# A change to a kernel

A Trainium2 kernel in Tile. Each change is traced through the code before it is run; then its result is given, and at the end why.

## The inputs

From the reference program:

~~~python
D_MODEL = 1024
BATCH = 1
SEQ = 512
DEPTH = 1
MEM_LEN = 256
EPS = 1e-6
BRANCH_WIDTH = 512
N_BRANCH = 3
A_WIDTH = BRANCH_WIDTH
A_HEADS = 8
A_HEAD_DIM = A_WIDTH // A_HEADS
A_CONV = 4
RG_C = 8.0
B_HEADS = 4
B_DK = BRANCH_WIDTH // B_HEADS
B_DV = BRANCH_WIDTH // B_HEADS
B_CONV = 4
B_CHUNK = 64
C_WIDTH = BRANCH_WIDTH
C_GROUP = 16
C_GROUPS = C_WIDTH // C_GROUP
C_STATE = 64
X_HEADS = 4
X_HEAD_DIM = D_MODEL // X_HEADS
D_FF = 3 * D_MODEL
FFN_CONV = 3
IN_SPLITS = (A_WIDTH, A_WIDTH,
             B_HEADS * B_DK, B_HEADS * B_DK,
             B_HEADS * B_DV, B_HEADS * B_DV,
             B_HEADS, B_HEADS,
             C_WIDTH,
             N_BRANCH * D_MODEL)
D_IN = sum(IN_SPLITS)
kernel_name = "hybrid_rglru_deltanet_s5_block"
~~~

The reference program's inputs, by name, type and shape:

~~~text
x: float32 [1, 512, 1024]
mem: float32 [1, 256, 1024]
mix_norm: float32 [1, 1024]
w_in: float32 [1, 1024, 6664]
b_gate: float32 [1, 3072]
a_conv_w: float32 [1, 4, 512]
a_conv_b: float32 [1, 512]
a_w_r: float32 [1, 8, 64, 64]
a_b_r: float32 [1, 512]
a_w_i: float32 [1, 8, 64, 64]
a_b_i: float32 [1, 512]
a_lam: float32 [1, 512]
b_conv_w: float32 [1, 4, 1536]
b_a_log: float32 [1, 4]
b_dt_bias: float32 [1, 4]
b_norm: float32 [1, 128]
c_lam_re: float32 [1, 32, 64]
c_lam_im: float32 [1, 32, 64]
c_log_dt: float32 [1, 32]
c_b_re: float32 [1, 32, 64, 16]
c_b_im: float32 [1, 32, 64, 16]
c_c_re: float32 [1, 32, 16, 64]
c_c_im: float32 [1, 32, 16, 64]
c_d: float32 [1, 512]
c_glu_w: float32 [1, 512, 512]
c_glu_b: float32 [1, 512]
w_branch: float32 [1, 3, 512, 1024]
w_out: float32 [1, 1024, 1024]
xa_norm: float32 [1, 1024]
mem_norm: float32 [1, 1024]
xa_w_q: float32 [1, 1024, 1024]
xa_w_kv: float32 [1, 1024, 2048]
xa_w_o: float32 [1, 1024, 1024]
ffn_norm: float32 [1, 1024]
ffn_w_up: float32 [1, 1024, 6144]
ffn_conv_w: float32 [1, 3, 6144]
ffn_conv_b: float32 [1, 6144]
ffn_w_down: float32 [1, 3072, 1024]
final_norm: float32 [1024]
~~~

## The kernel

This version passes the check below. Parts that the changes do not touch are left out, as marked.

~~~python
from contextlib import ExitStack
import numpy as np
import concourse.bass as bass
import concourse.tile as tile
from concourse import mybir
F32 = mybir.dt.float32
F32R = mybir.dt.float32r
AF = mybir.ActivationFunctionType
ALU = mybir.AluOpType
AX = mybir.AxisListType
EPS = 1e-6
GA_N = (2, 2, 0)
CH = 1.14
LV = 0.91
XW = 30.0
VW = 10.0
GW = 20.0
SPD = 30.0
NW = 20.0
MY = 8.0
RW = 9.69
IY = 1.6
VY = 2.41
RY = 2.6
M0 = 2.86
HY = 2.79
HRW = 4.0
TY = 2.4
NS, NP, WB = 18, 2, 3
WARM = 6
XA, GA, Q_, K_, V_, Z_ = 0, 4, 8, 12, 16, 20
# ... lines 32 to 64 left out
ORDER = weight_order()
class Layout:
    def __init__(self, items):
        self.off = {}
        n = 0
        for name, w in items:
            self.off[name] = (n, w)
            n += w
        self.n = n
PAR = Layout([
# ... lines 75 to 80 left out
CST = Layout([("ident", 128), ("ones", 128), ("triu", 128), ("pm", 128), ("nm", 128),
              ("q32", 64)])
class Kern:
    def __init__(self, ctx, tc, ap):
        self.tc, self.nc, self.ap = tc, tc.nc, ap
        self.sd = tc.nc.sync
        p = lambda name, bufs=1, **k: ctx.enter_context(tc.tile_pool(name=name, bufs=bufs, **k))
        self.cpool = p("const")
# ... lines 89 to 91 left out
        self.slots = p("slots", NS)
        self.tmp = p("tmp", 10)
        self.small = p("small", 2)
        self.ps = p("psm", 4, space=bass.MemoryType.PSUM)
# ... lines 96 to 102 left out
    def slot(self, name, dt=F32):
        return self.slots.tile([128, 2048], dt, tag="slot", name=name)
    def t512(self, name, dt=F32):
        return self.tmp.tile([128, 512], dt, tag="t", name=name)
    def psm(self, name):
        return self.ps.tile([128, 512], F32, tag="m", name=name)
    def psd(self, name):
        return self.pd.tile([128, 512], F32, tag="d", name=name)
    def par(self, name):
        o, w = PAR.off[name]
        return self.P[:, o:o + w]
    def cst(self, name):
        o, w = CST.off[name]
        return self.C[:, o:o + w]
    def act(self, out, in_, func=AF.Copy, **k):
        return self.nc.scalar.activation(out=out, in_=in_, func=func, **k)
    def tt(self, out, a, b, op, eng=None):
        return (eng or self.nc.vector).tensor_tensor(out=out, in0=a, in1=b, op=op)
    def ts(self, out, a, s1, s2=None, op0=ALU.mult, op1=None, eng=None):
        e = eng or self.nc.vector
        if op1 is None:
            return e.tensor_scalar(out=out, in0=a, scalar1=s1, scalar2=None, op0=op0)
        return e.tensor_scalar(out=out, in0=a, scalar1=s1, scalar2=s2, op0=op0, op1=op1)
    def stt(self, out, a, s, b, op0, op1):
        return self.nc.vector.scalar_tensor_tensor(out=out, in0=a, scalar=s, in1=b, op0=op0, op1=op1)
    def mm(self, out, lhsT, rhs, start, stop):
        return self.nc.tensor.matmul(out, lhsT=lhsT, rhs=rhs, start=start, stop=stop)
    def tr(self, out, in_):
        return self.nc.tensor.transpose(out, in_, self.cst("ident"))
    def start(self, g):
        e = [g, 0.0]
        self.gens.append(e)
        return e
    def pump(self, us):
        for e in list(self.gens):
            e[1] -= us
            while e[1] <= 0:
                try:
                    e[1] += next(e[0]) or 2.6
                except StopIteration:
                    self.gens.remove(e)
                    break
    def drain(self, e):
        while e in self.gens:
            self.pump(1.3)
    def mms(self, ps, ws, xs, first=True, last=True, pump=True):
        nk = len(ws)
        us = 0.216 * ps.shape[-1] / 512
# ... lines 151 to 160 left out
    def mms3(self, ps, w, e, x, first, last):
        p = self.passes([z[:, e * 128:(e + 1) * 128] for z in w], x)
        for q, (l, r) in enumerate(p):
            self.mm(ps, l, r, first and q == 0, last and q == 2)
    def w_dma(self, upto):
        while self.dma_i < min(upto, len(ORDER)):
            i = self.dma_i
            t = self.raw.tile([128, 1024], F32, tag="raw", name=f"raw{i}")
            self.nc.sync.dma_start(out=t, in_=self.ap["wts"][i])
            self.rawt[i] = t
            self.dma_i += 1
    def w_split(self, upto):
        while self.split_i < min(upto, len(ORDER)):
            i = self.split_i
            self.w_dma(i + 1)
            r = self.rawt.pop(i)
            h = self.whi.tile([128, 1024], F32R, tag="hi", name=f"whi{i}")
            l = self.wlo.tile([128, 1024], F32R, tag="lo", name=f"wlo{i}")
            self.act(h, r)
            self.tt(l, r, h, ALU.subtract)
            self.wt[i] = (h, l)
            self.split_i += 1
    def wnext(self, key, ahead=WB - 1):
        i = self.wi
        assert ORDER[i] == key, (ORDER[i], key)
        self.wi += 1
        self.w_split(i + 1 + ahead)
        self.w_dma(self.split_i + 1)
        return self.wt.pop(i)
    @staticmethod
    def passes(w, x):
        (wh, wl), (xh, xl) = w, x
        return [(wh, xh), (wh, xl), (wl, xh)]
    def group(self, keys, xs, n=512, late=1, pump=True, kouter=False):
        nk = len(xs)
        out = []
        ws = [self.wnext(k, ahead=max(0, WB - len(keys))) for k in keys] if len(keys) > 1 else None
# ... lines 198 to 206 left out
        return pss
    def split(self, hi, lo, src, scale=1.0):
        if isinstance(scale, float) and scale == 1.0:
            ins = self.act(hi, src)
            self.tt(lo, src, hi, ALU.subtract)
        else:
            ins = self.act(hi, src, scale=scale)
            self.stt(lo, src, scale, hi, ALU.mult, ALU.subtract)
        return ins
    def kx(self, name):
        t = [self.slot(f"{name}{i}") for i in range(2)]
        self.xs = t
        return [t[k // 4][:, (k % 4) * 512:(k % 4 + 1) * 512] for k in range(8)]
    def kslots(self, name, nk=8, n=512, dt=F32R):
        per = 2048 // n
        hs = [self.slot(f"{name}h{i}", dt) for i in range((nk + per - 1) // per)]
        ls = [self.slot(f"{name}l{i}", dt) for i in range((nk + per - 1) // per)]
        v = lambda s, k: s[k // per][:, (k % per) * n:(k % per + 1) * n]
        return [(v(hs, k), v(ls, k)) for k in range(nk)]
    def sumsq(self, acc, k, x, nk, n=512, apart=0, eng=None):
        s = acc if k == 0 else self.t512("sq")[:, :n]
        self.act(s, x, AF.Square)
        if k > 0 and k < nk - apart:
            self.tt(acc, acc, s, ALU.add, eng)
        return s
    def rstd(self, parts, n=512, bc=True, name="r", copy=True, pin=False):
        nt = n // 128
        ps = self.psd("ssp")
# ... lines 235 to 238 left out
        rt = self.small.tile([128, 4], F32, tag="rt", name="rt")
# ... lines 240 to 246 left out
    def bcast_rows(self, rt, name, copy=True):
# ... lines 248 to 252 left out
        ps = self.psd("rbp")
# ... lines 254 to 256 left out
        rb = self.small.tile([128, 512], F32, tag="rb", name="rb", bufs=1)
        self.act(rb[:, :nt * 128], ps[:, :nt * 128])
        return rb
    def run(self):
        nc = self.nc
        cp = self.cpool
        self.P = cp.tile([128, PAR.n], F32, name="par")
        self.C = cp.tile([128, CST.n], F32, name="cst")
        x = self.kx("x")
        self.eps = cp.tile([128, 1], F32, name="eps")
        xin = self.ap["xT"]
        w01 = [self.raw.tile([128, 1024], F32, tag="raw", name=f"raw{i}") for i in range(2)]
        for k in range(8):
# ... lines 270 to 272 left out
            if k % 2 == 0:
                for i in range(2):
                    c = slice(k * 128, k * 128 + 256)
                    nc.sync.dma_start(out=w01[i][:, c], in_=self.ap["wts"][i, :, c])
        self.dma_i = 2
        nc.sync.dma_start(out=self.C, in_=self.ap["cst"])
        z = self.t512("z")
        nc.vector.memset(z, 0.0)
        ps = self.psd("warm")
        for i in range(WARM):
            self.mm(ps[:, :256], z[:, :128], z[:, :256], True, True)
        nc.vector.memset(self.eps, EPS)
        self.pads = []
        for i in range(NP):
            t = cp.tile([128, 515], F32, name=f"pad{i}")
            nc.vector.memset(t[:, 0:3], 0.0)
            self.pads.append(t)
        self.padi = 0
        par5 = self.s5_params()
# ... lines 292 to 294 left out
        hl = [(self.whi.tile([128, 1024], F32R, tag="hi", name=f"whi{i}"),
               self.wlo.tile([128, 1024], F32R, tag="lo", name=f"wlo{i}")) for i in range(2)]
        for k in range(8):
            self.split(*xg[k], x[k], self.par("g_mix")[:, k:k + 1])
            if k % 2 == 0:
                c = slice(k * 128, k * 128 + 256)
                for i in range(2):
                    self.split(hl[i][0][:, c], hl[i][1][:, c], w01[i][:, c])
        self.wt = {0: hl[0], 1: hl[1]}
        self.split_i = 2
        for k in range(8):
            self.sumsq(acc, k, x[k], 8)
        pss = self.group([("uc", 0), ("uc", 1)], xg, kouter=True, pump=False)
        pss += self.group([("uc", 2)], xg, pump=False)
        rt, rb = self.rstd([acc])
        self.mixer(x, xg, rb, pss, par5)
    def conv(self, ps, taps, nt, bias, out, rb=None):
        t = self.pads[self.padi % NP]
        self.padi += 1
        if rb is None:
            self.act(t[:, 3:], ps)
        else:
            self.tt(t[:, 3:], ps, rb, ALU.mult)
        if bias is None:
            self.act(out, t[:, 3:], AF.Copy, scale=taps[:, nt - 1:nt])
        else:
            self.act(out, t[:, 3:], AF.Identity, scale=taps[:, nt - 1:nt], bias=bias)
        for j in range(nt - 1):
            o = 3 - (nt - 1) + j
            self.stt(out, t[:, o:o + 512], taps[:, j:j + 1], out, ALU.mult, ALU.add)
    def mixer(self, x, xg, rb, pss, par5):
        nc = self.nc
        cp = self.cpool
        bcw = self.par("b_cw")
        self.sub_done = self.dgates_done = self.s5_done = self.br0_done = self.z_done = False
        self.mg = None
        self.uperm = self.slot("uperm")
        def s5_delta():
            yield from par5
            yield from self.s5()
            self.s5_done = True
        self.start(s5_delta())
        for i in range(4):
            ps = pss[i] if i < 3 else self.group([("uc", i)], xg)[0]
            nrj = lambda a: a.rearrange("p (n r j) -> p n r j", r=2, j=4)
            self.tt(self.uperm[:, i * 512:(i + 1) * 512].rearrange("p (j r n) -> p n r j", r=2, j=4), nrj(ps), nrj(rb), ALU.mult)
        h = self.kslots("h")
        for k in range(8):
            tk = self.t512("ht")
            self.stt(tk, x[k], self.par("g_mix")[:, k:k + 1], rb, ALU.mult, ALU.mult)
            self.split(*h[k], tk)
        self.kraw, self.qraw, self.vraw = self.slot("kraw"), self.slot("qraw"), self.slot("vraw")
        def qkv_evac(ps, t, rb=None):
            dst, h = {K_: self.kraw, Q_: self.qraw, V_: self.vraw}[t // 4 * 4], t % 4
            a = self.t512("cv")
            w = t - Q_
            self.conv(ps, bcw[:, w * 4:w * 4 + 4], 4, None, a, rb)
            self.act(dst[:, h * 512:(h + 1) * 512], a, AF.Silu)
        for t in list(range(K_, K_ + 4)) + list(range(Q_, Q_ + 4)) + list(range(V_, V_ + 4)):
            early = K_ <= t < K_ + 3
            ps = self.group([("in", t)], xg if early else h)[0]
            qkv_evac(ps, t, rb if early else None)
            if t == K_ + 3:
                self.wg = [cp.tile([128, 256], F32, name=f"wg{i}") for i in range(2)]
                for i in range(2):
                    self.wg_dma(i)
            if t == Q_:
# ... lines 362 to 365 left out
                for k in range(8):
                    for q in range(2):
                        self.mm(pb[:16], w3[:, k, :16], h[k][q], k == 0 and q == 0, k == 7 and q == 1)
                    self.pump(0.43)
                bt = self.t512("bt")[0:16]
# ... lines 371 to 374 left out
                self.ba = cp.tile([128, 4, 8], F32, name="ba")
# ... lines 376 to 383 left out
        for i in range(4):
# ... lines 385 to 390 left out
            self.act(ga, ps, AF.Gelu_apprx_tanh)
            rgs.append(self.start(self.rglru(i, xf, ga)))
            if i == 1:
                self.z = self.slot("z")
# ... lines 395 to 398 left out
        hbg = cp.tile([128, 24], F32, name="hbg")
# ... lines 400 to 403 left out
        def gates(br, mp):
            tg = []
            for j in range(2):
                m = 2 * mp + j
                ps = self.group([("gate", br * 8 + m)], h)[0]
                u = tga[:, m * 512:(m + 1) * 512] if br == 0 and m < 4 else self.t512("gu")
                self.act(u, ps, AF.Tanh, scale=0.5, bias=hbg[:, br * 8 + m:br * 8 + m + 1])
                tg.append(u)
            return tg
        for br in (0, 2, 1):
            tgs = [gates(br, mp) for mp in range(GA_N[br])] if br != 1 else []
            if br == 0:
                for g in rgs:
                    self.drain(g)
                y = self.ya
            elif br == 2:
# ... lines 420 to 424 left out
                y = self.yc
            else:
                while self.mg is None:
                    self.pump(1.3)
# ... lines 429 to 434 left out
            for mp in range(4):
                tg = tgs[mp] if mp < len(tgs) else gates(br, mp)
                w = self.wnext(("br", br, mp))
                for j in range(2):
# ... lines 439 to 441 left out
                    if br == 0:
                        self.stt(mv(m), tg[j], 1.0, ps, ALU.add, ALU.mult)
                    else:
                        t = self.t512("pr")
                        self.stt(t, tg[j], 1.0, ps, ALU.add, ALU.mult)
                        self.stt(mv(m), t, 0.5 if br == 2 else 1.0, mv(m), ALU.mult, ALU.add)
                    if br == 1:
                        self.split(*msp[m], mv(m))
        self.x = self.kx("x1")
        self.residual("out", msp, 0.5, "g_xa", first=True)
        self.attention()
    def residual(self, key, xs, scale, gname, first=False):
        acc = self.t512("acc2")
        xg = None
        groups = [[0, 1]] + [[m] for m in range(2, 8)]
        for g in groups:
            pss = self.group([(key, m) for m in g], xs, pump=False)
            for m, ps in zip(g, pss):
                if first:
                    x0 = self.t512("x0")
                    self.nc.sync.dma_start(out=x0, in_=self.ap["xT"][:, m])
                else:
                    x0 = self.x[m]
                self.stt(self.x[m], ps, scale, x0, ALU.mult, ALU.add)
                if xg is None:
                    xg = self.kslots("xg")
# ... lines 468 to 470 left out
    def delta(self):
        nc = self.nc
        sm = lambda name, w, dt=F32: self.cpool.tile([128, w], dt, name=name)
# ... lines 474 to 476 left out
        vtok = self.vraw
        ss = sm("ss", 32)
        for ti, (src, dst) in enumerate(((self.kraw, None), (self.qraw, None), (self.vraw, vtok))):
            for h in range(4):
                ps = self.psd("trp")
# ... lines 482 to 484 left out
                if ti < 2:
                    jk = self.t512("junk")
                    for n in range(4):
                        c = slice(n * 128, (n + 1) * 128)
                        self.act(jk[:, c], ps[:, c], AF.Square,
                                 accum_out=ss[:, ti * 16 + h * 4 + n:ti * 16 + h * 4 + n + 1])
                if ti == 2:
                    self.act(hv(dst, h), ps)
        rk, rq, nrk, br, nbr = (sm(n, 16) for n in ("rk", "rq", "nrk", "bvr", "nbr"))
        self.act(ss, ss, AF.Sqrt, bias=self.eps)
        nc.vector.reciprocal(out=ss, in_=ss)
        rk = ss[:, 0:16]
        self.ts(rq, ss[:, 16:32], 128 ** -0.5)
        self.ts(nrk, rk, -1.0)
        while not self.dgates_done:
            yield
# ... lines 501 to 512 left out
        for h in range(4):
# ... lines 514 to 516 left out
            R = E = hv(Rs, h)
            D, DT = self.t512("D"), self.t512("DT")
# ... lines 519 to 523 left out
            self.act(E, R, AF.Exp)
            self.act(D, D, AF.Exp, scale=-1.0)
            self.act(DT, DT, AF.Exp)
            pk, pq = self.psd("pk"), self.psd("pq")
            for n in range(4):
                c = slice(n * 128, (n + 1) * 128)
                self.mm(pk[:, c], un(self.kraw, h, n), un(self.kraw, h, n), True, True)
                self.mm(pq[:, c], un(self.kraw, h, n), un(self.qraw, h, n), True, True)
            yield 0.5
            for n in range(4):
                c = slice(n * 128, (n + 1) * 128)
                self.stt(un(nA, h, n), pk[:, c], nbr[:, h * 4 + n:h * 4 + n + 1], D[:, c], ALU.mult, ALU.mult)
            self.tt(hv(qk, h), pq, DT, ALU.mult)
            self.act(hv(ktok, h), pt)
# ... lines 538 to 542 left out
        dA = self.dr.tile([16, 4, 32, 32], F32, name="dA")
        dX = self.dr.tile([2, 16, 4, 32, 16], F32, name="dX")
# ... lines 545 to 554 left out
        yield NW
        nc.vector.memset(nB[:, 0::33], 1.0)
        for h in range(4):
            self.tt(u4(hv(ktok, h)), u4(hv(ktok, h)), kd[:, h * 4:h * 4 + 4].unsqueeze(2).to_broadcast([128, 4, 128]), ALU.mult)
        b3 = nB.rearrange("p (i j) -> p i j", i=32)
        x3 = X32.rearrange("p (i j) -> p i j", i=32)
        for i in range(1, 32):
            nj, nc_ = (i, i) if i < 16 else (i + 1, 16)
            o = tm[:, :nj * nc_].rearrange("p (c j) -> p c j", c=nc_)
            self.tt(o, b3[:, i, :nj].unsqueeze(1).to_broadcast([128, nc_, nj]),
                    x3[:, :nj, :nc_].rearrange("p j c -> p c j"), ALU.mult)
            nc.vector.tensor_reduce(out=x3[:, i, :nc_], in_=o, axis=AX.X, op=ALU.add)
            if i % 3 == 0 or i > 16:
                yield IY
# ... lines 569 to 571 left out
        X = self.slot("X")
        self.gz(X, 0.0)
        xv = X.rearrange("p (u c) -> p u c", u=16)
        for b in range(4):
            for s in range(2):
                c = 32 * b + 16 * s
                nc.gpsimd.dma_start(out=xv[32 * b:32 * b + 32, :, c:c + 16], in_=dX[s, :, b].rearrange("u i j -> i u j"))
        Z = self.Zi = self.slot("Zi")
        self.sub_done = True
        yield XW
        for h in range(4):
            nc.vector.transpose(hv(Z, h), hv(X, h))
        msk = self.cst("q32")
        u8 = lambda t: t.rearrange("p (u c) -> p u c", u=8)
        sec = lambda t: t.rearrange("p (k s c) -> p k s c", s=2, c=32)[:, :, 1, :]
        Qt = []
        for gi in range(2):
# ... lines 589 to 594 left out
            Q = self.t512("Qt")
            self.tt(u8(Q[:96]), u8(ps[:96]), msk[:96].unsqueeze(1).to_broadcast([96, 8, 64]), ALU.mult)
            Qt.append(Q)
        for gi in range(2):
            ps = self.psd("Zp")
# ... lines 600 to 604 left out
            self.tt(zs, zs, ps[:96].rearrange("p (u k c) -> p u k c", u=8, c=32), ALU.add)
        lo, up = slice(0, 64), slice(64, 128)
        lo8 = lambda t, g: t[lo, g * 1024:(g + 1) * 1024].rearrange("p (u c) -> p u c", u=8)
        for gi in range(2):
# ... lines 609 to 614 left out
        for gi in range(2):
# ... lines 616 to 620 left out
            Q = self.t512("Qt")
            self.act(Q[lo], ps[lo])
            Qt.append(Q)
        for gi in range(2):
            ps = self.psd("Zp")
# ... lines 626 to 635 left out
        S = None
        vt = lambda n: vtok.rearrange("p (h n c) -> p h n c", h=4, n=4)[:, :, n, :]
        for n in range(4):
            r = self.t512("r")
            r3 = r.rearrange("p (h c) -> p h c", h=4)
            if S is not None:
# ... lines 642 to 645 left out
                for h in range(4):
                    self.stt(r3[:, h], pm[:, h * 128:(h + 1) * 128], nrk[:, h * 4 + n:h * 4 + n + 1], vt(n)[:, h], ALU.mult, ALU.add)
            else:
                nc.vector.tensor_copy(r3, vt(n))
            pv = self.psd("vn")
            for h in range(4):
# ... lines 652 to 655 left out
            if n < 3:
                pS = self.psd("Sp")
                for h in range(4):
                    c = slice(h * 128, (h + 1) * 128)
                    self.mm(pS[:, c], un(kdec, h, n), vn[:, c], True, True)
            po = self.psd("op")
            for h in range(4):
                c = slice(h * 128, (h + 1) * 128)
                if S is not None:
                    self.mm(po[:, c], un(qeT, h, n), S[:, c], True, False)
                self.mm(po[:, c], un(qk, h, n), vn[:, c], S is None, True)
            yield CH
            if n < 3:
                Sn = self.t512("S")
                for h in range(4):
                    c = slice(h * 128, (h + 1) * 128)
                    if S is None:
                        nc.vector.tensor_copy(Sn[:, c], pS[:, c])
                    else:
                        self.stt(Sn[:, c], S[:, c], gt[:, h * 4 + n:h * 4 + n + 1], pS[:, c], ALU.mult, ALU.add)
                S = Sn
            self.act(ov(n), po.rearrange("p (h c) -> p h c", h=4))
            jk = self.t512("junk")
            for h in range(4):
                self.act(jk[:, h * 128:(h + 1) * 128], un(qeT, h, n), AF.Square,
                         accum_out=oss[:, n * 4 + h:n * 4 + h + 1])
        rqn = rq.rearrange("p (h n) -> p n h", h=4)
        o3 = oss.rearrange("p (n h) -> p n h", n=4)
        self.tt(o3, o3, rqn, ALU.mult)
        self.tt(o3, o3, rqn, ALU.mult)
        self.act(oss, oss, AF.Sqrt, scale=1.0 / 128, bias=self.eps)
        nc.vector.reciprocal(out=oss, in_=oss)
        self.tt(o3, o3, rqn, ALU.mult)
        yield 6
# ... lines 690 to 692 left out
        for n in range(4):
# ... lines 694 to 698 left out
            yield
            self.stt(full.rearrange("p (h n c) -> p h n c", h=4, n=4)[:, :, n, :],
                     ps.rearrange("p (h c) -> p h c", h=4), self.par("b_norm"), z3[:, :, n, :], ALU.mult, ALU.mult)
        for h in range(4):
            self.split(*yb[h], hv(full, h))
        self.yb = yb
    def gt(self, out, a, b, op):
        return self.pin(self.nc.gpsimd.tensor_tensor(out=out, in0=a, in1=b, op=op))
    def gs(self, out, a, s1, s2=None, op0=ALU.mult, op1=None):
        return self.pin(self.ts(out, a, s1, s2, op0, op1, eng=self.nc.gpsimd))
    def gz(self, out, v=0.0):
        return self.pin(self.nc.gpsimd.memset(out, v))
    def pin(self, ins):
        self.tc.keep_in_program_order(ins)
        return ins
    def exp(self, out, x, k, r, e):
        M = 12582912.0
# ... lines 716 to 731 left out
    def delta_gates(self):
        sm = lambda name, w: self.cpool.tile([128, w], F32, name=name)
# ... lines 734 to 736 left out
        bv = lambda t: t.rearrange("p (h n) -> p h n", h=4)
        self.act(bv(beta), ba[:, :, 0:4].rearrange("p c h -> p h c"), AF.Tanh, scale=0.5)
        self.gs(xs[:, 16:20], self.par("a_lam"), -1.0)
        self.gs(t[:, 20:24], self.par("b_alog"), 1.0)
        self.gs(beta, beta, 0.5, 0.5, ALU.mult, ALU.add)
        self.gt(bv(xs[:, :16]), ba[:, :, 4:8].rearrange("p c h -> p h c"),
                self.par("b_dtb").unsqueeze(2).to_broadcast([128, 4, 4]), ALU.add)
        x, w = xs[:, :20], slice(0, 20)
        self.gs(t[:, w], x, 0.0, -2.0, ALU.max, ALU.mult)
        self.gt(t[:, w], t[:, w], x, ALU.add)
# ... lines 747 to 749 left out
        yield SPD
        self.pin(self.nc.vector.reciprocal(out=s, in_=s))
        self.gt(s, s, t[:, w], ALU.mult)
        self.gt(s2, s, s, ALU.mult)
# ... lines 754 to 778 left out
        self.gcd = self.dr.tile([16, 128], F32, name="gcd")
# ... lines 780 to 782 left out
    def wg_dma(self, i):
        self.sd.dma_start(out=self.wg[i % 2], in_=self.ap["wrg"][i])
    def rglru(self, i, xf, ga):
        nc = self.nc
        c = slice(i, i + 1)
        wg = self.wg[i % 2]
        yield 6
# ... lines 790 to 795 left out
        t, u, a, b = (self.t512(f"rg{q}") for q in range(4))
        self.act(t, pr, AF.Tanh, scale=0.5, bias=self.hbr[:, c])
        self.act(b, pi, AF.Tanh, scale=0.5, bias=self.hbi[:, c])
        self.act(a, t, AF.Exp, scale=self.n4[:, c], bias=self.n4[:, c])
        self.act(u, t, AF.Tanh, scale=self.s4[:, c], bias=self.s4[:, c])
        self.act(t, a, AF.Square)
        self.stt(b, b, 1.0, xf, ALU.add, ALU.mult)
        yield 2.6
        self.stt(u, t, 1.0, u, ALU.add, ALU.mult)
        self.act(u, u, AF.Sqrt, scale=0.25)
        nc.vector.memset(u[:, 0:1], 0.5)
        yield 2.6
        self.tt(b, b, u, ALU.mult)
        nc.vector.tensor_tensor_scan(out=t, data0=a, data1=b, initial=0.0, op0=ALU.mult, op1=ALU.add)
        self.tt(t, t, ga, ALU.mult)
        yield 1.3
        self.split(*self.ya[i], t)
    def s5_params(self):
# ... lines 814 to 816 left out
        def sm(w):
            o = _o[0]
            _o[0] += w
            assert _o[0] <= 2048
            return s5p[:, o:o + w]
        self.s5P = self.cpool.tile([128, 304], F32, name="s5P")
        self.BC = self.slot("BC")
        lr, li, ld = self.par("lam_re"), self.par("lam_im"), self.par("log_dt")
        W = 32
# ... lines 826 to 831 left out
        M = 12582912.0
# ... lines 833 to 836 left out
        c3 = float(np.float32(2 * np.pi - 6.28125 - 0.0019350051879882812))
        for j, c in enumerate((c1, c2, c3)):
            gs(t1, k, -c)
            gt(r, t1, r if j else th, ALU.add)
        gs(r, r, 3.1415925, -3.1415925, ALU.min, ALU.max)
        self.exp(rho, x, t1, t2, dt)
        yield 0
        self.sd.dma_start(out=self.BC, in_=self.ap["bc"])
        self.pin(self.act(tnh, x, AF.Tanh, scale=0.5))
        self.pin(self.act(sn, r, AF.Sin))
        self.pin(self.act(hs, r, AF.Sin, scale=0.5))
        gt(hs, hs, hs, ALU.mult)
        gs(hs, hs, 2.0)
# ... lines 850 to 854 left out
        AR, AI = sm(5 * W), sm(5 * W)
# ... lines 856 to 861 left out
        def cmul(outr, outi, xr, xi, yr, yi, n):
            v = lambda t: t[:, :n * W].rearrange("p (t g) -> p t g", t=n)
            b = lambda t: t.unsqueeze(1).to_broadcast([128, n, W])
            gt(v(T1), xr, b(yr), ALU.mult)
            gt(v(T2), xi, b(yi), ALU.mult)
            gt(outr, v(T1), v(T2), ALU.subtract)
            gt(v(T1), xr, b(yi), ALU.mult)
            gt(v(T2), xi, b(yr), ALU.mult)
            gt(outi, v(T1), v(T2), ALU.add)
# ... lines 871 to 877 left out
        yield 14
        self.pin(nc.vector.reciprocal(out=dn, in_=dn))
        gt(t1, ar1, lr, ALU.mult)
        gt(t2, ai, li, ALU.mult)
# ... lines 882 to 887 left out
        FR, FI = sm(4 * W), sm(4 * W)
        v4 = lambda t: t.rearrange("p (t g) -> p t g", t=4)
        cmul(v4(FR), v4(FI), a3[:, 0:4], i3[:, 0:4], fr, fi, 4)
        lo, up = slice(0, 64), slice(64, 128)
        Q1, Q2 = T1, T2
        gs(Q1[lo], FR[lo], 1.0)
# ... lines 894 to 924 left out
        for rows, s in ((lo, 0), (up, 1)):
            for z, t in enumerate((cs, sn, rho)):
                gs(self.s5P[rows, 256 + 16 * z:272 + 16 * z], ev(t)[rows, s], 1.0)
    def s5_tables(self):
        gt, gs = self.gt, self.gs
        u_re, u_im, rho = (self.s5P[:, 256 + 16 * z:272 + 16 * z] for z in range(3))
        rot = self.slot("rot")
        C, S = (t.rearrange("p (q m) -> p q m", q=16) for t in (rot[:, :1024], rot[:, 1024:]))
        self.s5R = (C, S, rho)
        self.gz(C[:, :, 0], 1.0)
        self.gz(S[:, :, 0], 0.0)
        gs(C[:, :, 1], u_re, 1.0)
        gs(S[:, :, 1], u_im, 1.0)
        self.s5_double(1, 16, gt)
    def s5_double(self, n, top, tt):
        C, S, _ = self.s5R
        K1, K2 = (self.t512(z).rearrange("p (q m) -> p q m", q=16) for z in ("k1", "k2"))
        while n < top:
            w = min(n, 63 - n)
            a, b = slice(1, w + 1), slice(n + 1, n + w + 1)
            bc = lambda t: t[:, :, n:n + 1].to_broadcast([128, 16, w])
            k1, k2 = K1[:, :, :w], K2[:, :, :w]
# ... lines 947 to 953 left out
    def s5(self):
        nc = self.nc
        lo, up = slice(0, 64), slice(64, 128)
        Br, Bi, CC = (self.BC[:, i * 512:(i + 1) * 512] for i in range(3))
        Cr, Ci = (self.BC[:, 1536 + i * 256:1792 + i * 256].rearrange("p (q c) -> p q c", c=16) for i in range(2))
        ud = self.dr.tile([32, 16, 4, 128], F32, name="ud")
# ... lines 960 to 962 left out
        Q1, Q2 = self.s5Q
        self.act(CC[up], CC[up], scale=-1.0)
        yield 6
        U = self.slot("U")
# ... lines 967 to 973 left out
        G = self.s5G
        for e in range(4):
            g8 = slice(8 * e, 8 * e + 8)
            o, tv = (t.rearrange("p (g t c) -> p g t c", g=8, t=4) for t in (Vt[:, e * 512:(e + 1) * 512], self.t512("s5t")))
            pv = lambda p: p.rearrange("p (t g) -> p g t", t=4)[:, g8, ::-1].unsqueeze(3).to_broadcast([128, 8, 4, 16])
# ... lines 979 to 987 left out
        for e in range(5):
# ... lines 989 to 993 left out
            if e > 0:
                pvs = [self.psd("pv5") for _ in range(2)]
                for i in range(2):
# ... lines 997 to 1001 left out
                    yield VY
            else:
                yield VY
            if e < 4:
                g4 = G[e // 2].rearrange("p (q i s k) -> p q i s k", q=8, i=2, s=2)[:, 4 * (e % 2):4 * (e % 2) + 4]
                p4 = ps.rearrange("p (q i k) -> p q i k", q=4, i=2)
                for s, rows in enumerate((lo, up)):
                    self.act(g4[rows, :, :, s], p4[rows])
            if e > 0:
                q4 = slice(4 * (e - 1), 4 * e)
                pn = [t.rearrange("p (q r n) -> p r q n", q=4, r=2) for t in pvs]
                for i in range(2):
# ... lines 1014 to 1023 left out
        F = [self.slot("F0"), self.slot("F1")]
        for t in F:
            self.gz(t, 0.0)
        kd = self.dr.tile([16, 32, 4, 16], F32, name="kd5")
# ... lines 1028 to 1032 left out
        T = self.slot("T")
# ... lines 1034 to 1043 left out
        for k, e in ((0, 0), (1, 0), (0, 1), (1, 1)):
            q8 = slice(8 * e, 8 * e + 8)
            ta, tb = (self.t512(n).rearrange("p (q t c) -> p q t c", q=8, t=4) for n in ("fa", "fb"))
            pv = lambda i: pa[:, i].rearrange("p t q -> p q t")[:, q8].unsqueeze(3).to_broadcast([128, 8, 4, 16])
            cv = lambda c: c[:, q8].unsqueeze(2).to_broadcast([128, 8, 4, 16])
            self.tt(ta, pv(k), cv(Cr), ALU.mult)
            self.tt(tb, pv(k + 1), cv(Ci), ALU.mult)
            for s, rows in enumerate((lo, up)):
                self.tt(f5[k][rows, s, q8], ta[rows], tb[rows], ALU.add)
            yield 2.6
# ... lines 1054 to 1063 left out
        for e in range(4):
            q4 = slice(4 * e, 4 * e + 4)
            ta, tb = (self.t512(n).rearrange("p (o q n) -> p o q n", o=2, q=4) for n in ("ra", "rb5"))
            b2 = lambda t: t[:, q4].unsqueeze(1).to_broadcast([128, 2, 4, 64])
            D = self.t512("D5")[:, :256].rearrange("p (q m) -> p q m", q=4)
# ... lines 1069 to 1076 left out
            for o in range(2):
                nc.vector.tensor_tensor_scan(out=fl(ta[:, o]), data0=fl(D), data1=fl(wd[:, o, q4]),
                                             initial=0.0, op0=ALU.mult, op1=ALU.add)
            yield TY
# ... lines 1081 to 1086 left out
        Y = T
        yd = self.dr.tile([32, 16, 4, 128], F32, name="yd")
        for e in range(4):
            q4 = slice(4 * e, 4 * e + 4)
            H = [self.t512(f"H{i}") for i in range(2)]
            h4 = [t.rearrange("p (q r n) -> p r q n", q=4, r=2) for t in H]
# ... lines 1093 to 1105 left out
            for u in range(4):
                c = slice((4 * e + u) * 128, (4 * e + u + 1) * 128)
                d = slice(u * 128, (u + 1) * 128)
                self.mm(ps[:, d], F[0][:, c], H[0][:, d], True, False)
                self.mm(ps[:, d], F[1][:, c], H[1][:, d], False, False)
                self.mm(ps[:, d], T[:, c], U[:, c], False, True)
                yield 0.65
            self.act(Y[:, e * 512:(e + 1) * 512], ps)
# ... lines 1114 to 1121 left out
        for i in range(4):
# ... lines 1123 to 1125 left out
            self.sd.dma_start(out=uu, in_=ud[8 * i:8 * i + 8].rearrange("g c j n -> (g c) (j n)"))
            us.append(uu)
        yield 5
        self.ygs = self.kslots("ygs", 4)
        for i in range(4):
            c = slice(i * 512, (i + 1) * 512)
            self.stt(yp[:, c], us[i], self.par("c_d")[:, i:i + 1], yp[:, c], ALU.mult, ALU.add)
            self.act(yp[:, c], yp[:, c], AF.Gelu_apprx_tanh)
            self.split(*self.ygs[i], yp[:, c])
            yield 1.3
    def glu(self):
        hb = self.cpool.tile([128, 4], F32, name="hglu")
        self.gs(hb, self.par("glu_b"), 0.5)
        yc = self.kslots("yc", 4)
        for mp in range(2):
            w = self.wnext(("glu", mp))
            for j in range(2):
# ... lines 1143 to 1145 left out
                t, y = self.t512("gl"), self.t512("yg")
                self.act(t, ps, AF.Tanh, scale=0.5, bias=hb[:, m:m + 1])
                self.tt(y, *self.ygs[m], ALU.add)
                self.stt(t, t, 1.0, y, ALU.add, ALU.mult)
                pn = lambda a: a.rearrange("p (j r n) -> p n r j", r=2, j=4)
                nj = lambda a: a.rearrange("p (n r j) -> p n r j", r=2, j=4)
                self.split(nj(yc[m][0]), nj(yc[m][1]), pn(t))
        self.yc = yc
    def mem_keys(self, mem):
        self.ks = self.kslots("ks", 8, 256)
        for m in range(8):
            ps = self.group([("wk", m)], self.mg, n=256)[0]
            self.drain(mem)
            t = self.t512("kt")[:, :256]
            self.tt(t, ps[:, :256], self.rbm[:, :256], ALU.mult)
            self.split(*self.ks[m], t)
    def mem_values(self):
        vs = [[self.slot(f"vs{a}{b}", F32R) for b in range(1)] for a in range(2)]
        vh, vl = self.vs = vs[0][0], vs[1][0]
        for c in range(2):
            pss = [self.psm("psv") for _ in range(2)]
            for kp in range(4):
                w = self.wnext(("wv", c, kp))
                for k2 in range(2):
                    k = kp * 2 + k2
                    a = [t[:, k2 * 512:(k2 + 1) * 512] for t in w]
                    for mt in range(2):
                        b = [t[:, mt * 128:(mt + 1) * 128] for t in self.mg[k]]
                        for q, (l, r) in enumerate(self.passes(b, a)):
                            self.mm(pss[mt], l, r, k == 0 and q == 0, k == 7 and q == 2)
                    self.pump(1.36)
            for mt in range(2):
                d = slice(mt * 1024 + c * 512, mt * 1024 + (c + 1) * 512)
                self.split(vh[:, d], vl[:, d], pss[mt], self.rtm[:, mt:mt + 1])
    def attention(self):
# ... lines 1181 to 1183 left out
        vh, vl = self.vs
        rt, _ = self.rstd([acc], bc=False)
        sc16 = self.small.tile([128, 4], F32, tag="sc16", name="sc16")
        self.ts(sc16, rt, 1.0 / 16)
        qs, os_ = {}, {}
        nmx, sums = (self.cpool.tile([128, 16], F32, name=n) for n in ("nmx", "sums"))
        def two(name):
            t = self.slot(name, F32R)
            c = lambda i: t[:, i * 512:(i + 1) * 512]
            return [(c(0), c(1)), (c(2), c(3))]
        def head(h):
            pt = [self.psd(f"ptr{i}") for i in range(2)]
            probs = []
            for tp in range(2):
                ps = self.psd("sc")
                for t2 in range(2):
                    t = tp * 2 + t2
                    for k in range(2):
                        a = [z[:, t * 128:(t + 1) * 128] for z in qs[h][k]]
                        for q, (l, r) in enumerate(self.passes(a, ks[2 * h + k])):
                            self.mm(ps[:, t2 * 256:(t2 + 1) * 256], l, r, k == 0 and q == 0, k == 1 and q == 2)
                yield
                e = self.t512("prob")
                probs.append(e)
                i0 = h * 4 + tp * 2
                nc.vector.tensor_reduce(out=nmx[:, i0:i0 + 2], in_=ps.rearrange("p (t m) -> p t m", t=2), axis=AX.X, op=ALU.max)
                self.stt(nmx[:, i0:i0 + 2], nmx[:, i0:i0 + 2], -1.0, sc16[:, tp * 2:tp * 2 + 2], ALU.mult, ALU.mult)
                for t2 in range(2):
                    t = tp * 2 + t2
                    self.act(e[:, t2 * 256:(t2 + 1) * 256], ps[:, t2 * 256:(t2 + 1) * 256], AF.Exp,
                             scale=sc16[:, t:t + 1], bias=nmx[:, i0 + t2:i0 + t2 + 1],
                             accum_out=sums[:, i0 + t2:i0 + t2 + 1])
                nc.vector.reciprocal(out=sums[:, i0:i0 + 2], in_=sums[:, i0:i0 + 2])
                self.tt(e.rearrange("p (t m) -> p t m", t=2), e.rearrange("p (t m) -> p t m", t=2),
                        sums[:, i0:i0 + 2].unsqueeze(2).to_broadcast([128, 2, 256]), ALU.mult)
# ... lines 1219 to 1226 left out
            for mt in range(2):
                hi, lo = self.t512("ph", F32R), self.t512("pl", F32R)
                self.split(hi, lo, pt[mt])
                pp.append((hi, lo))
            yield
            os_[h] = two("os")
            for d in range(2):
                ps = self.psd("pv")
                for mt in range(2):
                    o = mt * 1024 + h * 256 + d * 128
                    a = [z[:, o:o + 128] for z in (vh, vl)]
                    for q, (l, r) in enumerate(self.passes(a, pp[mt])):
                        self.mm(ps, l, r, mt == 0 and q == 0, mt == 1 and q == 2)
                yield
                self.split(*os_[h][d], ps)
        for h in range(4):
            keys = [("wq", 2 * h), ("wq", 2 * h + 1)]
            pss = self.group(keys, x1g, late=2) if h == 0 else [self.group([k], x1g)[0] for k in keys]
            qs[h] = two("qs")
            for d in range(2):
# ... lines 1247 to 1252 left out
    def ffn(self):
        nc = self.nc
        xg, acc = self.xg, self.acc
        fw, fb = self.par("f_cw"), self.par("f_cb")
        sl = [self.slot(f"xt{i}") for i in range(2)]
        self.xt = [sl[t // 2][:, (t % 2) * 1024:(t % 2 + 1) * 1024] for t in range(4)]
        self.gfin = self.slot("gfin")[:, :1024]
        nc.sync.dma_start(out=self.gfin, in_=self.ap["gfin"].partition_broadcast(128))
        def by_tokens(c, t):
            ps = self.psd("trf")
            for k in range(4):
                self.tr(ps[:, k * 128:(k + 1) * 128], self.x[4 * c + k][:, t * 128:(t + 1) * 128])
            self.act(self.xt[t][:, c * 512:(c + 1) * 512], ps)
        for half in range(2):
            act = self.kslots("act", 12)
            for i in range(12 * half, 12 * half + 12):
                if i == 0:
                    pss = self.group([("up", 0), ("up", 24)], xg, pump=False)
                    _, self.rb = self.rstd([acc])
                else:
                    pss = [self.group([("up", t)], xg, pump=False)[0] for t in (i, 24 + i)]
                uu = []
                for ps, t in zip(pss, (i, 24 + i)):
                    u = self.t512("fu")
                    self.conv(ps, fw[:, t * 3:t * 3 + 3], 3, fb[:, t:t + 1], u, self.rb)
                    uu.append(u)
                self.act(uu[0], uu[0], AF.Gelu_apprx_tanh)
                self.tt(uu[0], uu[0], uu[1], ALU.mult)
                self.split(*act[i - 12 * half], uu[0])
                if 2 <= i < 10:
                    by_tokens(*divmod(i - 2, 4))
            if half == 0:
                for c in range(2):
                    pss = [(self.psd, self.psm)[c]("psdn") for _ in range(4)]
                    for kp in range(6):
                        w = self.wnext(("down", c, kp))
                        for e in range(2):
                            self.tok_mms(pss, act[2 * kp + e], w, e, kp == 0 and e == 0, kp == 5 and e == 1)
                    for t in range(4):
                        xc = self.xt[t][:, c * 512:(c + 1) * 512]
                        self.tt(xc, pss[t], xc, ALU.add)
        banks = [[(self.psd, self.psm)[c]("psdn") for _ in range(4)] for c in range(2)]
        for q in range(9):
            w = self.wnext(("dn9", q))
            for e in range(2):
                c, k = divmod(2 * q + e, 9)
                self.tok_mms(banks[c], act[k], w, e, k == 0, False)
        ws = [self.wnext(("dn3", q)) for q in range(3)]
        ss, bs, rs = (self.cpool.tile([128, n], F32, name=f"fin{n}") for n in (8, 4, 5))
        dummy = self.act(rs[:, 4:5], self.eps, AF.Sqrt)
        self.tc.keep_in_program_order(dummy)
        for t in range(4):
            ys = []
            for c in range(2):
                ps = banks[c][t]
                for k in range(3):
                    a = [z[:, t * 128:(t + 1) * 128] for z in act[9 + k]]
                    m = [z[:, c * 512:(c + 1) * 512] for z in ws[k]]
                    for q, (l, r) in enumerate(self.passes(a, m)):
                        self.mm(ps, l, r, False, k == 2 and q == 2)
                xc = self.xt[t][:, c * 512:(c + 1) * 512]
                self.tt(xc, ps, xc, ALU.add)
                jk = self.t512("sq")
                self.act(jk, xc, AF.Square, accum_out=ss[:, 2 * t + c:2 * t + c + 1])
                if c == 0:
                    self.ts(bs[:, t:t + 1], ss[:, 2 * t:2 * t + 1], 1.0 / 1024, EPS, ALU.mult, ALU.add)
                y = self.t512("y")
                self.tt(y, xc, self.gfin[:, c * 512:(c + 1) * 512], ALU.mult)
                ys.append(y)
            r = rs[:, t:t + 1]
            self.act(r, ss[:, 2 * t + 1:2 * t + 2], AF.Sqrt, scale=1.0 / 1024, bias=bs[:, t:t + 1])
            nc.vector.reciprocal(out=r, in_=r)
            self.act(ys[0], ys[0], scale=r)
            nc.scalar.dma_start(out=self.ap["out"][t * 128:(t + 1) * 128, :512], in_=ys[0])
            self.ts(ys[1], ys[1], r)
            nc.sync.dma_start(out=self.ap["out"][t * 128:(t + 1) * 128, 512:], in_=ys[1])
    def tok_mms(self, pss, a, w, e, first, last):
        m = [z[:, e * 512:(e + 1) * 512] for z in w]
        for t, ps in enumerate(pss):
            for q, (l, r) in enumerate(self.passes([z[:, t * 128:(t + 1) * 128] for z in a], m)):
                self.mm(ps, l, r, first and q == 0, last and q == 2)
    def mem_prep(self):
        nc = self.nc
        while not self.sub_done:
            yield
        sl = [self.slot(f"mg{i}", F32R) for i in range(2)]
        mg = [tuple(sl[k // 4][:, (2 * (k % 4) + z) * 256:(2 * (k % 4) + z + 1) * 256] for z in range(2)) for k in range(8)]
        acc = self.t512("macc")[:, :256]
        ms = [self.t512("mem") for _ in range(4)]
        for i, m in enumerate(ms):
            nc.scalar.dma_start(out=m, in_=self.ap["memT"][:, i * 512:(i + 1) * 512])
        yield MY
        for k in range(8):
            xk = ms[k // 2][:, k % 2 * 256:(k % 2 + 1) * 256]
            ins = self.split(*mg[k], xk, self.par("g_mem")[:, k:k + 1])
            if k == 0:
                self.tc.keep_in_program_order(ins)
            self.sumsq(acc, k, xk, 8, 256)
            if k % 2:
                yield 1.0
        self.gz(self.Zi[:, :1])
        self.mg = mg
        rt, _ = self.rstd([acc], n=256, bc=False)
        yield RY
        rb = self.bcast_rows(rt[:, :2], "rm")
        self.rtm = self.cpool.tile([128, 2], F32, name="rtm")
        self.rbm = self.cpool.tile([128, 256], F32, name="rbm")
        nc.vector.tensor_copy(self.rtm, rt[:, :2])
        nc.vector.tensor_copy(self.rbm, rb[:, :256])
def body(tc, ap):
    with ExitStack() as ctx:
        Kern(ctx, tc, ap).run()
def tiles_of(inputs):
    f = lambda a: np.ascontiguousarray(a, dtype=np.float32)
    w_in, w_br, w_glu = inputs["w_in"][0], inputs["w_branch"][0], inputs["c_glu_w"][0]
    kv, up, dn = inputs["xa_w_kv"][0], inputs["ffn_w_up"][0], inputs["ffn_w_down"][0]
    def lt(w, c0, k0=0, nk=8):
        return w[k0 * 128:(k0 + nk) * 128, c0:c0 + 128].reshape(nk, 128, 128).transpose(1, 0, 2)
    out = np.empty((len(ORDER), 128, 1024), np.float32)
    for i, key in enumerate(ORDER):
        t, o = key[0], out[i]
        if t == "in":
# ... lines 1375 to 1383 left out
        elif t in ("br", "glu"):
            w = w_br[key[1]] if t == "br" else w_glu
            for j in range(2):
                o.reshape(128, 2, 4, 128)[:, j] = lt(w, (2 * key[-1] + j) * 128, nk=4)
# ... lines 1388 to 1401 left out
        elif t == "dn3":
            o[:] = dn[(21 + key[1]) * 128:(22 + key[1]) * 128]
        else:
            w = {"out": inputs["w_out"], "wq": inputs["xa_w_q"], "wo": inputs["xa_w_o"]}[t][0]
            o.reshape(128, 8, 128)[:] = lt(w, key[1] * 128)
# ... lines 1407 to 1410 left out
    def put(name, a):
        o, w = CST.off[name]
        c[:, o:o + w] = a
# ... lines 1414 to 1422 left out
def host_arrays(inputs):
    inputs = {k: np.asarray(v) for k, v in inputs.items()}
    par = np.zeros((128, PAR.n), np.float32)
    def put(name, a):
        o, w = PAR.off[name]
        par[:, o:o + w] = np.asarray(a).reshape(128, w)
# ... lines 1429 to 1441 left out
    put("b_alog", np.tile(inputs["b_a_log"][0], (128, 1)))
    put("b_dtb", np.tile(inputs["b_dt_bias"][0], (128, 1)))
# ... lines 1444 to 1448 left out
    put("lam_re", np.tile(inputs["c_lam_re"][0].T, (2, 1)))
    put("lam_im", np.tile(inputs["c_lam_im"][0].T, (2, 1)))
    put("log_dt", np.tile(inputs["c_log_dt"][0], (128, 1)))
    wrg = np.zeros((128, 2, 4, 128), np.float32)
    for j, w in enumerate((inputs["a_w_r"][0], inputs["a_w_i"][0])):
        for h in range(8):
            s = slice((h % 2) * 64, (h % 2) * 64 + 64)
            wrg[s, j, h // 2, s] = w[h]
    two = lambda a: np.tile(a.reshape(64, 512), (2, 1))
# ... lines 1458 to 1462 left out
    return {
# ... lines 1464 to 1469 left out
        "bc": np.ascontiguousarray(bc),
        "gfin": np.ascontiguousarray(inputs["final_norm"]).reshape(1024),
    }
def kernel(**inputs):
    import concourse.bacc as _bacc
    from concourse.bass_utils import run_bass_kernel_spmd as _run
    arrays = host_arrays(inputs)
    nc = _bacc.Bacc("TRN2", target_bir_lowering=False, num_devices=1, dynamic_dma_scratch_size=4096)
    ap = {n: nc.dram_tensor(n, a.shape, F32, kind="ExternalInput").ap() for n, a in arrays.items()}
    ap["out"] = nc.dram_tensor("out", (512, 1024), F32, kind="ExternalOutput").ap()
    with tile.TileContext(nc, schedule_with_timeline_sim=True) as tc:
        body(tc, ap)
    r = _run(nc, [arrays], core_ids=[0])
    return np.ascontiguousarray(r.results[0]["out"]).reshape(1, 512, 1024)
~~~

## The check

Each version is built for the chip and then run in the instruction-level simulator with its race detector on. The run must end, and the outputs must be finite and agree with the reference within bounds. A version can fail by a data race, a semaphore race, a deadlock, NaN or inf, wrong values, a read of memory that it has not written, or a refusal by the build. The simulator fills memory that was never written with NaN and refuses most reads of bytes that still belong to an earlier tile. Tile gives a tile its slot at its first write; tiles of one tag take their slots in the order in which the code first writes them, while other ready work may be reordered; a deadlock over slots is found when the kernel is built. The race detector takes semaphore waits and drains, with what follows from them, as order. Queue order serves between TensorE's matmuls and transposes, except in the row-tile case below; on another engine it does not order a compute instruction's write after an earlier compute instruction's read, whatever the distance. It also counts as data races, when nothing orders them, two engines on one PSUM bank and 32-partition quadrant, reads included; two matmuls from different row tiles of one tiling mode into one bank and quadrant; and two Pool instructions in which different Q7 cores both read or both write the same 16 partitions, the cores being counted from each operand's start partition. A wait on an engine's compute instruction covers its earlier compute instructions. Most reads of SBUF or PSUM bytes last written under another tensor's name are refused, padding included.

## Change 1, to the kernel above

~~~diff
--- before.py
+++ after.py
@@ -1298,34 +1298,35 @@
                 c, k = divmod(2 * q + e, 9)
                 self.tok_mms(banks[c], act[k], w, e, k == 0, False)
         ws = [self.wnext(("dn3", q)) for q in range(3)]
-        ss, bs, rs = (self.cpool.tile([128, n], F32, name=f"fin{n}") for n in (8, 4, 5))
-        dummy = self.act(rs[:, 4:5], self.eps, AF.Sqrt)
+        ss, bs, rs = (self.cpool.tile([128, 12], F32, name=f"fin{n}") for n in range(3))
+        dummy = self.act(rs[:, 11:12], self.eps, AF.Sqrt)
         self.tc.keep_in_program_order(dummy)
         for t in range(4):
-            ys = []
-            for c in range(2):
-                ps = banks[c][t]
+            r = rs[:, t:t + 1]
+            xt = self.xt[t]
+            for n in range(2):
+                c = slice(n * 512, (n + 1) * 512)
+                ps = banks[n][t]
                 for k in range(3):
                     a = [z[:, t * 128:(t + 1) * 128] for z in act[9 + k]]
-                    m = [z[:, c * 512:(c + 1) * 512] for z in ws[k]]
-                    for q, (l, r) in enumerate(self.passes(a, m)):
-                        self.mm(ps, l, r, False, k == 2 and q == 2)
-                xc = self.xt[t][:, c * 512:(c + 1) * 512]
-                self.tt(xc, ps, xc, ALU.add)
+                    for q, (l, m) in enumerate(self.passes(a, [z[:, c] for z in ws[k]])):
+                        self.mm(ps, l, m, False, k == 2 and q == 2)
+                self.tc.keep_in_program_order(self.tt(xt[:, c], ps, xt[:, c], ALU.add))
                 jk = self.t512("sq")
-                self.act(jk, xc, AF.Square, accum_out=ss[:, 2 * t + c:2 * t + c + 1])
-                if c == 0:
-                    self.ts(bs[:, t:t + 1], ss[:, 2 * t:2 * t + 1], 1.0 / 1024, EPS, ALU.mult, ALU.add)
-                y = self.t512("y")
-                self.tt(y, xc, self.gfin[:, c * 512:(c + 1) * 512], ALU.mult)
-                ys.append(y)
-            r = rs[:, t:t + 1]
-            self.act(r, ss[:, 2 * t + 1:2 * t + 2], AF.Sqrt, scale=1.0 / 1024, bias=bs[:, t:t + 1])
-            nc.vector.reciprocal(out=r, in_=r)
-            self.act(ys[0], ys[0], scale=r)
-            nc.scalar.dma_start(out=self.ap["out"][t * 128:(t + 1) * 128, :512], in_=ys[0])
-            self.ts(ys[1], ys[1], r)
-            nc.sync.dma_start(out=self.ap["out"][t * 128:(t + 1) * 128, 512:], in_=ys[1])
+                i = 2 * t + n
+                self.act(jk, xt[:, c], AF.Square, accum_out=ss[:, i:i + 1])
+                if n == 0:
+                    self.stt(bs[:, i:i + 1], ss[:, i:i + 1], 1.0 / 1024, self.eps, ALU.mult, ALU.add)
+                    bias = bs[:, i:i + 1]
+                    y = self.t512("y")
+                    self.tt(y, xt[:, c], self.gfin[:, c], ALU.mult, nc.gpsimd)
+            self.act(r, ss[:, i:i + 1], AF.Sqrt, scale=1.0 / 1024, bias=bias)
+            self.tc.keep_in_program_order(nc.vector.reciprocal(out=r, in_=r))
+            self.act(y, y, scale=r)
+            nc.scalar.dma_start(out=self.ap["out"][t * 128:(t + 1) * 128, :512], in_=y)
+            y = self.t512("y1")
+            self.tc.keep_in_program_order(self.stt(y, xt[:, 512:], r, self.gfin[:, 512:], ALU.mult, ALU.mult))
+            nc.sync.dma_start(out=self.ap["out"][t * 128:(t + 1) * 128, 512:], in_=y)
     def tok_mms(self, pss, a, w, e, first, last):
         m = [z[:, e * 512:(e + 1) * 512] for z in w]
         for t, ps in enumerate(pss):
~~~

### Trace

1. Hunks, in the diff's order.
 - `ss, bs, rs` in `cpool`: widths 8, 4, 5 become 12, 12, 12; names `fin8/fin4/fin5` become `fin0/fin1/fin2`.
 - `dummy` writes `rs[:, 11:12]` instead of column 4.
 - The tail loop renames `c` to `n`, and `c` becomes a column slice. `r` and `xt` are bound at the top of the trip, and the rhs variable of the matmul becomes `m`.
 - The residual add into `xt[:, c]` is kept in program order.
 - `bs` goes from `ts` with two immediates to `stt` with `self.eps`, indexed by `i`.
 - The first half's gain product moves to `nc.gpsimd`. The second half's product and scale become one `stt` into a new `y1` tile (tag "t").
 - `reciprocal` and the final `stt` are kept in program order. The two output DMAs keep their queues and regions.

2. Tiles `fin*`. Before, 32, 16 and 20 bytes per partition pad to 32 each, 96 in all. Now 48 bytes pad to 64 each, 192 in all. Growth is 96 bytes per partition. The full sum cannot be formed, since the PAR widths and the `raw`, `whi` and `wlo` pool lines are left out. The three names differ from each other, and no printed `cpool` tile is called `fin0`, `fin1` or `fin2`.

3. Column indices. `i = 2 * t + n`. Trip t=0: i=0, then 1. Trip t=2: 4, then 5. Trip t=3: 6, then 7. `ss` is written at 0..7, inside 12. `bs` is written only for n=0, at columns 0, 2, 4, 6, and `bias = bs[:, i:i + 1]` is bound at that moment, so when i becomes 2t+1 the bias still names column 2t. After the inner loop `ss[:, i:i + 1]` is column 2t+1, the second half's sum. `r` is `rs[:, t]`, columns 0..3, disjoint from column 11.

4. Does any name shadow break `r`? The old loop used `for q, (l, r)`, which is why `r` was bound late. The new one uses `for q, (l, m)` and `self.mm(ps, l, m, ...)`, so `r` survives. The list comprehension over `a` uses `z`, and the rhs list uses `z` and `c`, with `c` the slice of the current n. `t` is untouched: `t` inside `t512` is only a tag string. Closed by `self.passes(a, [z[:, c] for z in ws[k]])`.

5. Matmuls. For t=0, n=0: `ps = banks[0][0]`, k=0..2, three passes each, 9 matmuls, all with start False, stop on k=2, q=2. For n=1: `banks[1][0]`, rhs columns 512:1024. For t=3: `banks[0][3]`, `banks[1][3]`, lhsT columns 384:512. `ws[k]` is the `(h, l)` pair from `wnext`, and `passes` unpacks a two-element list as it does a tuple. These are the same products in the same order as before. The start came from `tok_mms(banks[c], act[k], w, e, k == 0, False)`, at 2q+e = 0 and 9, which is unchanged.

6. PSUM access. Each bank gets TensorE writes, then one VectorE read in `self.tt(xt[:, c], ps, xt[:, c], ALU.add)`. That instruction has one PSUM input and one SBUF input, within the rule of at most one tensor from PSUM. The Pool product reads `xt` and `gfin`, both slices of `slots` tiles in SBUF, and writes a `tmp` tile. The Trainium skill bars GpSimd from PSUM, and no operand here is in PSUM. No second engine is brought onto any bank.

7. `self.stt(bs[:, i:i + 1], ss[:, i:i + 1], 1.0 / 1024, self.eps, ALU.mult, ALU.add)`. Shapes are all [128, 1] fp32 at partition 0. `self.eps` was written by `nc.vector.memset(self.eps, EPS)` in `run`, under its own name. The value is ss0/1024 + 1e-6. The Sqrt then gives sqrt(ss1/1024 + ss0/1024 + 1e-6), the same quantity as before.

8. First half of the output. `y` is written on Pool as xt0·gfin0 and scaled in place by ScalarE with `scale=r`, after `reciprocal` on VectorE. Then `nc.scalar.dma_start` reads it. The chain is DVE add → Pool product → ACT scale → DMA, all on tracked tiles, so each cross-engine edge gets a semaphore. `gfin` is loaded by a broadcast DMA early in `ffn`; Pool becomes a second reader, and its wait on the DMA comes from the same tracking. Both inputs are [128, 512] fp32, the form `gt` already gives to this engine.

9. Can two Pool instructions on different cores meet on the same partitions? The new ones all start at partition 0 in every operand, so core k serves 16k..16k+15 each time. The earlier Pool work with operands at partition 64 that is printed here is in `s5_params`, and its results feed `s5`, whose output reaches these operands through the branches and the residual.

10. Second half. `y = self.t512("y1")` rebinds `y` only after `nc.scalar.dma_start(... in_=y)` has been traced on the old tile. The `stt` gives (xt1 · r) · gfin1. `xt[:, 512:]` of a 1024-wide view is 512 columns, as are `gfin[:, 512:]` and `y`. All SBUF inputs start in quadrant 0, so the hang that the Trainium skill ties to two inputs in different quadrants is absent. `r` as scalar follows `reciprocal` on the same engine. That skill warns that such a read can be stale without a semaphore; the tracked write to `rs` supplies it. Algebra: the old form was (x·g)·r, the new one (x·r)·g, a difference of rounding only.

11. Slots of tag "t" (10 in `tmp`). Per trip the first writes in code order are `sq`, `y`, `sq`, `y1`: four tiles, sixteen in all. Before, the order was `sq`, `y`, `sq`, `y`, also four. Tile number 11 (third trip's `sq`, n=1) takes the place of tile 1 (first trip's `sq`), whose only access is long past in code. `y` lives across two further first writes before its DMA. Every release wanted by a new tile therefore belongs to earlier code.

12. Can the kept order close a cycle? The pinned instructions are `dummy` on ACT, then per trip two adds, the reciprocal and the final `stt` on DVE. DVE in code order: add n=0, stt bs, add n=1, reciprocal, stt y1. Add n=1 needs only matmuls and the earlier `by_tokens` and half-0 adds into `xt`. The reciprocal needs ACT's Sqrt, which needs `Square` n=1 and `bs`, both earlier in code. The next trip's add needs nothing from later code. All edges (data, slot, kept order) point forward in code order, so no cycle forms, whichever exact strength the pin has. Its calls receive instructions: `tt` and `stt` both return the engine call's result, and `pin` already passes a vector `reciprocal`.

13. Removed lines. The old `y` for c=1 and its `self.ts(ys[1], ys[1], r)` are gone; nothing later reads `ys`. All eight output blocks (t=0..3, two halves) are still written: rows t·128..t·128+127, columns 0:512 and 512:1024.

14. Weighing. No step led to a failure. The riskiest new access is Pool's read of `xt[:, c]` and write of `y`, which ScalarE rescales in place; it closes on `self.tt(y, xt[:, c], self.gfin[:, c], ALU.mult, nc.gpsimd)` having only tracked, full-partition SBUF operands. What remains is the 96 bytes of growth in a full SBUF whose total cannot be formed, and the unseen inside of the pin. The expectation is that the version will build, finish and agree with the reference.

Verdict before the run: it passes the check (chance of passing: 90 in 100).

### Result

The version passed the check.

## Why change 1 passed

A near version deadlocked:

~~~text
DeadlockException: Deadlock detected!
Tile fin12_8339 (needed by I-8354, InstTensorScalarPtr from kernel.py::127) is waiting for a slot of tag 'fin12' (without tag= or offset=, a tile's tag is its name) of pool 'const' (bufs=1); all of that tag's slots are held by fin12_8338.
If the tiles on a line above must be live at the same time, raise bufs= for their tag or give some of them another tag.
  line 1482, in kernel: with tile.TileContext(nc, schedule_with_timeline_sim=True) as tc:
~~~

From that version to this one:

~~~diff
--- before.py
+++ after.py
@@ -1299,13 +1299,13 @@
                 self.tok_mms(banks[c], act[k], w, e, k == 0, False)
         ws = [self.wnext(("dn3", q)) for q in range(3)]
-        ss, bs, rs = (self.cpool.tile([128, n], F32, name=f"fin{n}") for n in (12, 12, 5))
-        dummy = self.act(rs[:, 4:5], self.eps, AF.Sqrt)
+        ss, bs, rs = (self.cpool.tile([128, 12], F32, name=f"fin{n}") for n in range(3))
+        dummy = self.act(rs[:, 11:12], self.eps, AF.Sqrt)
         self.tc.keep_in_program_order(dummy)
         for t in range(4):
-            r, bias = rs[:, t:t + 1], self.eps
+            r = rs[:, t:t + 1]
             xt = self.xt[t]
-            cuts = (0, 512, 1024) if t < 3 else (0, 512, 768, 1024)
-            for n, c in enumerate(slice(*z) for z in zip(cuts, cuts[1:])):
-                ps = banks[c.start // 512][t][:, c.start % 512:c.start % 512 + c.stop - c.start]
+            for n in range(2):
+                c = slice(n * 512, (n + 1) * 512)
+                ps = banks[n][t]
                 for k in range(3):
                     a = [z[:, t * 128:(t + 1) * 128] for z in act[9 + k]]
@@ -1314,10 +1314,9 @@
                 self.tc.keep_in_program_order(self.tt(xt[:, c], ps, xt[:, c], ALU.add))
                 jk = self.t512("sq")
-                i = 3 * t + n
-                self.act(jk[:, :c.stop - c.start], xt[:, c], AF.Square, accum_out=ss[:, i:i + 1])
-                if c.stop < 1024:
-                    self.stt(bs[:, i:i + 1], ss[:, i:i + 1], 1.0 / 1024, bias, ALU.mult, ALU.add)
+                i = 2 * t + n
+                self.act(jk, xt[:, c], AF.Square, accum_out=ss[:, i:i + 1])
+                if n == 0:
+                    self.stt(bs[:, i:i + 1], ss[:, i:i + 1], 1.0 / 1024, self.eps, ALU.mult, ALU.add)
                     bias = bs[:, i:i + 1]
-                if n == 0:
                     y = self.t512("y")
                     self.tt(y, xt[:, c], self.gfin[:, c], ALU.mult, nc.gpsimd)
~~~

The easy place to break was the allocation of the three tail tiles. In `cpool`, made by `p("const")` with `bufs=1`, a tile without `tag=` or `offset=` takes its name as tag. This rule comes from the message. The near version wrote `for n in (12, 12, 5)` with `name=f"fin{n}"`, so `ss` and `bs` were both `fin12` and shared one slot.

`ss` takes it at its first accumulator write. The first write of `bs`, `self.stt(bs[:, i:i + 1], ss[:, i:i + 1], ...)`, then needs the slot while reading `ss` itself, and later trips still write `ss`. Neither can finish. The message fits: `fin12_8339` is needed by I-8354, an InstTensorScalarPtr (likely that `stt`), and the slot is held by `fin12_8338` (likely `ss`).

The passing line is `self.cpool.tile([128, 12], F32, name=f"fin{n}") for n in range(3)`: names `fin0`, `fin1`, `fin2`, three tags, three slots. In the kernel before the change, widths 8, 4 and 5 differed, which kept the names apart.

The near version also cut the last trip into 512, 256 and 256 columns. Its build stopped at the slots, so that part was not run.

On a chip. No chip run of this version is shown, and a pass in the simulator leaves that open.

The trace in hindsight. The forecast was right. Step 2 decided it: it derived `fin0/fin1/fin2` and found the names distinct, though without saying that equal names would share one slot. Step 14 ranked the Pool product as riskiest instead; that closure also holds.

Step 11 is false where it says "`y` lives across two further first writes before its DMA": only one, the n=1 `sq`, comes between, since the DMA is traced before `y1` is written. Its slot conclusion stands.

Step 9 rests partly on left-out lines of `s5_params`, and step 12 on the unseen strength of `keep_in_program_order`. The pass settles for the checker the doubts about space, the pin and the Pool operands.

To carry over. When tiles of a `bufs=1` pool get names built from a number such as their width, and a change alters those numbers, write out each name and check that tiles live together do not share one, because the name is the tag when neither `tag=` nor `offset=` is given.
